# A change to a kernel

A Trainium2 kernel in raw Bass. Each change is traced through the code before it is run; then its result is given, and at the end why.

## The inputs

From the reference program:

~~~python
D_MODEL = 1024
BATCH = 1
SEQ = 512
DEPTH = 2
DEC_BATCH = 8
DEC_SEQ = 4
PAST_LEN = 512
PAGE_SIZE = 128
N_MIXERS = 2
N_ATTN_LAYERS = (DEPTH + 1) // 2
N_REC_LAYERS = DEPTH // 2
N_HEADS = 16
HEAD_DIM = D_MODEL // N_HEADS
KV_GROUPS = 2
HEADS_PER_GROUP = N_HEADS // KV_GROUPS
CMP_BLOCK = 32
CMP_STRIDE = 16
CMP_HIDDEN = 256
SEL_BLOCK = 64
SEL_TOPK = 16
WINDOW = 512
Q_BLOCK = 64
NSA_Q_COLS = N_HEADS * HEAD_DIM
NSA_KV_COLS = 6 * KV_GROUPS * HEAD_DIM
NSA_IN_COLS = NSA_Q_COLS + NSA_KV_COLS + 3 * N_HEADS
ATTN_SCALE = HEAD_DIM ** -0.5
FORCE_SCORE = 1e6
NEG_INF = -1e30
D_RNN = D_MODEL
RG_BLOCKS = 4
RG_BLOCK_DIM = D_RNN // RG_BLOCKS
RG_CONV = 4
RG_C = 8.0
D_FF = 3 * D_MODEL
FFN_CONV = 3
D_PLE = 256
ALPHA = (2 * DEPTH) ** 0.25
BETA = (8 * DEPTH) ** -0.25
LN_EPS = 1e-5
kernel_name = 'nsa_rglru_convffn_hybrid_step'
~~~

The reference program's inputs, by name, type and shape:

~~~text
x_prompt: float32 [1, 512, 1024]
x_sample: float32 [8, 4, 1024]
cache_nsa_kv: float32 [1, 40, 128, 4, 2, 64]
cache_nsa_win: float32 [1, 8, 512, 2, 2, 64]
state_rglru_h: float32 [1, 8, 1024]
state_rglru_conv: float32 [1, 8, 3, 1024]
state_ffn_conv: float32 [2, 8, 2, 6144]
page_table: int32 [8, 4]
p_prompt: float32 [2, 1, 512, 256]
p_sample: float32 [2, 8, 4, 256]
nsa_w_in: float32 [1, 1024, 1840]
nsa_w_out: float32 [1, 1024, 1024]
nsa_cmp_pe: float32 [1, 2, 32, 64]
nsa_cmp_w1: float32 [1, 2, 32, 64, 256]
nsa_cmp_b1: float32 [1, 2, 256]
nsa_cmp_w2: float32 [1, 2, 256, 64]
rg_w_in: float32 [1, 1024, 2048]
rg_conv_w: float32 [1, 4, 1024]
rg_conv_b: float32 [1, 1024]
rg_gate_a_w: float32 [1, 4, 256, 256]
rg_gate_a_b: float32 [1, 1024]
rg_gate_x_w: float32 [1, 4, 256, 256]
rg_gate_x_b: float32 [1, 1024]
rg_lambda: float32 [1, 1024]
rg_w_out: float32 [1, 1024, 1024]
ffn_w_up: float32 [2, 1024, 6144]
ffn_conv_w: float32 [2, 3, 6144]
ffn_conv_b: float32 [2, 6144]
ffn_w_down: float32 [2, 3072, 1024]
ln_mix_g: float32 [2, 1024]
ln_mix_b: float32 [2, 1024]
ln_ffn_g: float32 [2, 1024]
ln_ffn_b: float32 [2, 1024]
ple_w_proj: float32 [2, 256, 1024]
ple_w_gate: float32 [2, 1024, 1024]
~~~

## The kernel

This version passes the check below. Parts that the changes do not touch are left out, as marked.

~~~python
from contextlib import ExitStack
import numpy as np
import concourse.bass as bass
from concourse import mybir
F32 = mybir.dt.float32
F32R = mybir.dt.float32r
BF16 = mybir.dt.bfloat16
I32 = mybir.dt.int32
ALU = mybir.AluOpType
ACT = mybir.ActivationFunctionType
AX_X = mybir.AxisListType.X
P = 128
D = 1024
KT = D // P
SEQ = 512
NB, NS = 8, 4
HALF = 272
HP = 256
TOK = 2 * HALF
DW = HALF + 2
EARLY = 3
HD = 64
# ... lines 23 to 31 left out
CH = KT * P
OPW = 4624
# ... lines 34 to 67 left out
RAWS, SLOTS, AHEAD = 2, 4, 3
def taken(o):
    return TAKER[o], sum(1 for t in TAKER[:o + 1] if t == TAKER[o])
# ... lines 71 to 79 left out
U = 2 + SEQ + NB * 6
UO = U - 2
UR = 3 + SEQ + NB * 7
URO = UR - 3
def build(nc, a, outs):
    ctx = ExitStack()
    with ctx:
        def sb(name, cols, dt=F32, parts=P):
            return ctx.enter_context(nc.sbuf_tensor(name, [parts, cols], dt))
        def sem(name):
            return ctx.enter_context(nc.semaphore(name))
        RAW = sb("RAW", RAWS * CH)
        RING_AT = nc.sbuf_base
        RAW_AT = RING_AT - 4 * RAWS * CH
        HI, LO = sb("HI", SLOTS * CH, F32R), sb("LO", SLOTS * CH, F32R)
        XH, XL = sb("XH", OPW, F32R), sb("XL", OPW, F32R)
        GH, GL = sb("GH", OPW, F32R), sb("GL", OPW, F32R)
        X_AT = nc.sbuf_base
        GL_AT = X_AT - 4 * OPW
        GH_AT = GL_AT - 4 * OPW
        X = sb("X", KT * TOK)
# ... lines 101 to 109 left out
        ARENA_AT = nc.sbuf_base
        ARENA = sb("ARENA", NA)
        def over(name, base, col, cols):
            return nc.alloc_sbuf_tensor_at(name, [P, cols], F32R, offset=base + 4 * col)[:, :]
        PS = ctx.enter_context(nc.psum_tensor("PS", [P, 8, 512], F32))
        def carve(at, sizes):
            views = []
            for n in sizes:
                views.append(ARENA[:, at:at + n])
# ... lines 119 to 131 stand in the diff
        (PB,), _ = carve(at, [2048])
        QF = X[:, 0:NJ * SEQ].rearrange("p (j t) -> p j t", j=NJ)
        QS2 = [t[:, 0:NJ * SEQ].rearrange("p (j t) -> p j t", j=NJ) for t in (GH, GL)]
        PCH = [GH[:, 4096:4608], over("PCH1", ARENA_AT, at + 2048, 512)]
        PCL = [[GL[:, 4096:4352], GL[:, 4352:4608]], [over("PCL1", X_AT, 4096, 256), XH[:, 4352:4608]]]
        def shares(name, base, col, kts):
            return over(name, base, col, 2 * kts * 512).rearrange("p (r k q) -> p r k q", r=2, k=kts)
        PTSH = [shares("PTSH0", RING_AT, 4096, 2), shares("PTSH1", RING_AT, 0, 4)]
        PTSL = [shares("PTSL0", RING_AT, 6144, 2), shares("PTSL1", X_AT, 0, 4)]
        CACHE1 = [nc.alloc_sbuf_tensor_at(name, [P, 4096], F32, offset=base)[:, :]
                  for name, base in (("SEL1", GH_AT), ("WIN1", GL_AT))]
        KEPT = [[CACHE[:, 0:4096], CACHE[:, 4096:8192]], CACHE1]
        def kept(hb, r):
            return KEPT[hb][r].rearrange("p (b n c) -> p b n c", b=4, n=PAGES)
        PT2 = [t.rearrange("p (r k) -> p r k", r=2) for t in (XPR, KR)]
        OS2 = [VH_[:, 0:P], VH_[:, P:2 * P]]
        OTMP = VH_[:, 512:704]
        PTM2 = [KT4[:, 1024 + 384 * e:1408 + 384 * e].rearrange("p (r q) -> p r q", r=3) for e in range(2)]
        PMS2 = [KT4[:, 512 * e:512 * e + 512] for e in range(2)]
        (PP, SQ, RS, LT, PRAW), at_ln = carve(0, [KT * TOK, 2 * TOK, TOK, 2 * TOK, 2 * TOK])
        (EXT, CV, G1, PR, ST, CS), _ = carve(at_ln, [4 * U, 4 * U, U, TOK, 48 * 16, 48 * 18])
        (MP, XS4, DELTA), _ = carve(16160, [TOK, TOK, TOK])
        SQ8 = [PP[:, k * TOK:(k + 1) * TOK] for k in range(KT)]
        EV = (SQ[:, 0:TOK], SQ[:, TOK:2 * TOK])
        XSUM_ = LT[:, TOK:2 * TOK]
        (REC, RR, VV, REXT, RCV, RTM, LAST), _ = carve(0, [KT * TOK, KT * TOK, KT * TOK, 2 * UR, UR, 2 * TOK, 8 * 36])
        def t3(ap, n=KT):
            return ap.rearrange("p (k t) -> p k t", k=n)
        X3, PP3, REC3, RR3, VV3 = t3(X[:, :]), t3(PP), t3(REC), t3(RR), t3(VV)
        XH3, XL3 = t3(XH[:, 0:KT * TOK]), t3(XL[:, 0:KT * TOK])
        GH3, GL3 = t3(GH[:, 0:KT * TOK]), t3(GL[:, 0:KT * TOK])
        OPERANDS = ((XH, XL, XH3, XL3), (GH, GL, GH3, GL3))
        def with_params(buf):
            return buf[:, 0:KT * 2 * DW].rearrange("p (k h t) -> p k h t", k=KT, h=2)
# ... lines 166 to 171 left out
        def cached(op, b, gg):
            at = op[:, :].rearrange("p (m c) -> p m c", m=8)[:, :, gg * 256 + 32 * b:gg * 256 + 32 * b + 32]
            return at.rearrange("p m (n c) -> p n m c", n=PAGES)
# ... lines 175 to 193 left out
        kv_out, qk_hi, qk_lo, vcz_clear = sem("kv_out"), sem("qk_hi"), sem("qk_lo"), sem("vcz_clear")
        pc_scaled = sem("pc_scaled")
        ps_ready = sem("ps_ready")
        win_landed = sem("win_landed")
        hid_sum, hid_ready, w2_done, w2_took = sem("hid_sum"), sem("hid_ready"), sem("w2_done"), sem("w2_took")
# ... lines 199 to 204 stand in the diff
        o_ready, ot_done, ot_hi, ot_lo = sem("o_ready"), sem("ot_done"), sem("ot_hi"), sem("ot_lo")
        mean_done, sq_ready, var_done = sem("mean_done"), sem("sq_ready"), sem("var_done")
        shift_done, shift_took, d_pool, d_dve = sem("shift_done"), sem("shift_took"), sem("d_pool"), sem("d_dve")
        dg_hi, dg_lo, gb_ready, ev_ready = sem("dg_hi"), sem("dg_lo"), sem("gb_ready"), sem("ev_ready")
# ... lines 209 to 218 left out
        IN_COUNT = {name: 8 * n for n, name in enumerate(("x", "ln1_0", "x1", "ln1_1"))}
# ... lines 220 to 224 left out
        def group(n):
            m = (n % 8) // 2
            return (3 - n // 8 if n % 2 else n // 8), 4 * (m // 2), m % 2
        def unit(u):
            i, j0, gg = group(u // 4)
# ... lines 230 to 248 left out
        def scores_of(u, r=None):
            w = P * (unit(u)[0] + 1)
            if narrow(u):
                both = PS[:, 2 * (u % 2), 0:2 * w].rearrange("p (r k) -> p r k", r=2)
# ... lines 253 to 261 stand in the diff
            return x[64 * gg:64 * gg + 64, j:j + 4, c0:c0 + P]
        def side_by_side(dst, u, r):
            at = dst[:, :, 0:unit(u)[0] + 1, (u % 4) * P:(u % 4 + 1) * P]
            return at if r is None else at[:, r]
# ... lines 266 to 282 left out
        def maxima(v):
            at = 208 + 24 * (v % 2)
            return SMALL[:, at:at + 3], SMALL[:, at + 4:at + 6], SMALL[:, at + 8:at + 13], SMALL[:, at + 16:at + 19]
# ... lines 286 to 320 left out
        def split_lo(dve, c, t=None):
            s = c % SLOTS
            dve.wait_ge(hi_ready, dyn(c + 1, t, 24))
            nc.vector.tensor_tensor(LO[:, s * CH:(s + 1) * CH], RAW[:, (c % RAWS) * CH:(c % RAWS + 1) * CH],
                                    HI[:, s * CH:(s + 1) * CH].bitcast(F32), ALU.subtract).then_inc(lo_ready, 1)
# ... lines 326 to 336 left out
        def _(sp):
# ... lines 338 to 366 left out
        def _(pool):
# ... lines 368 to 411 left out
            pool.dma_start(outs["kcmp"], KR).then_inc(kv_out, 16)
            pool.dma_start(outs["kt4"], KT4).then_inc(kv_out, 16)
            pool.dma_start(outs["ks"], KS).then_inc(out_dma, 16)
# ... lines 415 to 422 left out
            for h in range(2):
                pool.dma_start(GS[:, h * 6:h * 6 + 6], gsc[h]).then_inc(gate_dma, 16)
# ... lines 425 to 437 left out
            pool.wait_ge(kv_out, 32)
# ... lines 439 to 441 left out
            for u in range(64):
# ... lines 443 to 445 left out
                for r in range(2):
# ... lines 447 to 449 left out
                    g.tensor_scalar(pr, pr, SMALL[:, c:c + 1], GT[:, g0:g0 + 1], ALU.mult, ALU.mult).then_inc(ps_ready, 1)
            pool.wait_ge(s_done, 64)
            load_cache(1)
            pool.wait_ge(pv_done, 16)
            pool.dma_start(X[:, :], a["x"]).then_inc(x_back, 16)
            g.memset(SMALL[:, 502:503], 0.0).then_inc(phase_end, 1)
            def tail(layer, ph):
# ... lines 457 to 464 left out
                for t in range(3):
                    for n in range(16):
# ... lines 467 to 478 left out
                        g.tensor_copy(CS[:, 144 * t + 18 * f:144 * t + 18 * f + 2], e[:, SEQ:SEQ + 2]).then_inc(pool_chain, 1)
# ... lines 480 to 489 left out
            def shift(idx):
                pool.wait_ge(shift_took, idx + 1)
                for k in range(POOL_D):
                    pool.wait_ge(xs_ready, 7 * idx + max(k, 1))
                    g.tensor_tensor(X3[:, k, :], X3[:, k, :], MP, ALU.subtract).then_inc(d_pool, 1)
            def affine(idx, gn, bn, layer):
                for k in range(KT):
                    pool.wait_ge(n_ready, 8 * idx + k + 1)
                    g.tensor_scalar(X3[:, k, :], X3[:, k, :], par(f"{gn}{layer}", k), par(f"{bn}{layer}", k),
                                    ALU.mult, ALU.add).then_inc(ln_out, 1)
# ... lines 500 to 513 left out
        def _(act):
# ... lines 515 to 518 left out
            for k in range(KT):
                act.wait_ge(x_landed[k // 2], 16)
                s.activation(XH3[:, k, :], X3[:, k, :], ACT.Copy).then_inc(in_hi, 1)
# ... lines 522 to 542 left out
            for n in range(15):
                act.wait_ge(tile_done, n + 1)
                o = banks(n)
                if n < 2:
                    for h in range(2):
                        dst = KR[:, n * 512:(n + 1) * 512].rearrange("p (r m h c) -> p h c m r", r=2, m=8, h=2)
                        chain.did(s.activation(dst[:, h], o[:, h, 0:HP].rearrange("p (c m r) -> p c m r", m=8, r=2),
                                               ACT.Copy))
                elif n < 6:
                    at = {2: 0, 3: 2, 4: 1, 5: 3}[n] * SEQ
                    chain.did(s.activation(KT4[:, at:at + SEQ].rearrange("p (h t) -> p h t", h=2),
# ... lines 554 to 556 left out
                else:
# ... lines 558 to 562 left out
                    qs = QS.rearrange("p (h b j s) -> p h b j s", h=2, b=4, j=NJ)
                    s.activation(qs[:, :, :, j, :], o[:, :, HP:HALF].rearrange("p h (b s) -> p h b s", b=4),
                                 ACT.Copy, scale=SCALE).then_inc(act_took, 1)
                if n < 6:
                    s.activation(KS[:, n * 32:(n + 1) * 32].rearrange("p (h t) -> p h t", h=2), o[:, :, HP:HALF],
# ... lines 568 to 578 left out
            for n in range(8):
# ... lines 580 to 588 left out
                else:
                    act.wait_ge(hid_sum, n // 2 + 1)
                    bt = SMALL[:, 8 + n // 2:9 + n // 2]
                    hs = HS[:, hh * 512:(hh + 1) * 512].rearrange("p (r c) -> p r c", c=32)[:, :, 0:NC]
# ... lines 593 to 596 left out
                if n == 3:
                    act.wait_ge(tr_done, 1)
                    chain.did(s.activation(KC, PS[:, 4, 0:256], ACT.Copy))
                    for gg in range(2):
                        for x in range(2):
# ... lines 602 to 608 stand in the diff
                    act.wait_ge(lo_ready, C0["w_out"])
                    for gg in range(2):
                        for x in range(2):
                            s.activation(KKH[64 * x:64 * x + 64, gg, :], KT4[64 * gg:64 * gg + 64, 0:1024],
                                         ACT.Copy).then_inc(qk_hi, 1)
                if n in (4, 6):
                    for j in range(2 * n - 8, 2 * n - 4, 2):
                        for gg in range(2):
                            rows = slice(64 * gg, 64 * gg + 64)
                            s.activation(QS2[gg][rows, j:j + 2, :], QF[rows, j:j + 2, :], ACT.Copy).then_inc(qk_hi, 1)
                if n == 7:
                    act.wait_ge(w2_done, 2)
                    vm = VM[0:32, :].rearrange("p (h c) -> p h c", h=2)
# ... lines 622 to 628 stand in the diff
                    ins.then_inc(w2_took, 1)
            act.wait_ge(tr_done, 2)
            for r in (32, 64):
                ins = s.activation(VM[r:r + 4, :].rearrange("p (h c) -> p h c", h=2),
# ... lines 633 to 650 left out
            def cmp_exp(c):
                act.wait_ge(sc_masked, c + 1)
                s.activation(SC, SC, ACT.Exp).then_inc(pc_ready, 1)
            def cmp_hi_part(c):
# ... lines 655 to 669 stand in the diff
                    s.activation(side_by_side(PTSH[n % 2], u, r), block_of(u, r, m), ACT.Copy).then_inc(pt_act, 1)
                if u in CMP_TRANS_AT:
                    cmp_hi_part(CMP_TRANS_AT[u])
                if u < 62:
# ... lines 674 to 680 stand in the diff
                nm, _, sm, _ = maxima(v)
                act.wait_ge(negmax_ready, u + 1)
                act.wait_ge(pt_done, blocks_done(62 + v) if v < 2 else transposed(u - 1))
                for r in range(2):
# ... lines 685 to 690 left out
            def sample_copy(v):
                act.wait_ge(pt_done, transposed(65 + v))
                if v >= 2:
                    act.wait_ge(pv_done, 16 + v - 1)
                s.activation(PT2[v % 2][:, 1, :], PS[:, 5, :], ACT.Copy).then_inc(pt_act, 1)
            def sample_out_hi(hb):
                act.wait_ge(ot_done, hb + 1)
                xo = XH3[:, :, hb * HALF + HP:(hb + 1) * HALF].rearrange("p j (b s) -> p b j s", b=4)
                s.activation(xo, sample_out(hb).rearrange("p (b j s) -> p b j s", b=4, j=NJ), ACT.Copy).then_inc(ot_hi, 1)
# ... lines 700 to 702 left out
            act.wait_ge(pv_done, 16)
# ... lines 704 to 714 left out
            act.wait_ge(ot_hi, 18)
            s.activation(SMALL[:, 509:510], SMALL[:, 1:2], ACT.Copy).then_inc(phase_end, 1)
            def d_wait(eng, idx, k):
                eng.wait_ge(d_pool, POOL_D * idx + min(k + 1, POOL_D))
                if k >= POOL_D:
                    eng.wait_ge(d_dve, (KT - POOL_D) * idx + k - POOL_D + 1)
            def centred(idx, o0, layer=None):
# ... lines 722 to 727 left out
                for k in range(KT):
# ... lines 729 to 744 left out
            def tail(layer):
                if layer == 0:
                    s.activation(SMALL[:, 508:509], SMALL[:, 1:2], ACT.Copy).then_inc(mid_hi, 1)
                ah, _, ah3, _ = OPERANDS[layer]
                _, _, bh3, _ = OPERANDS[1 - layer]
# ... lines 750 to 773 left out
                hi = lambda k: normal_hi(2 * layer, k, ah3, in_hi)
# ... lines 775 to 803 left out
                s.activation(ah[:, 0:2 * TOK], PRAW, ACT.Copy).then_inc(ph_ready, 1)
# ... lines 805 to 819 left out
                for k in range(KT):
# ... lines 821 to 827 left out
                    if layer == 0:
                        act.wait_ge(y_ready, k + 1)
                        s.activation(XH3[:, k, :], X3[:, k, :], ACT.Copy).then_inc(in_hi, 1)
# ... lines 831 to 884 left out
        def _(dve):
# ... lines 886 to 888 left out
            def sub_lo(dst, full, hi, s):
                return v.tensor_tensor(dst, full, hi.bitcast(F32), ALU.subtract).then_inc(s, 1)
# ... lines 891 to 909 left out
            def cmp_lo_prompt(kv, hi, dst, piece):
                dve.wait_ge(cs_hi, piece + 1)
                view = lambda t: t[:, :].rearrange("p (m c) -> p m c", m=8)[:, :, 512:OPR]
                for gg in range(2):
                    cols = slice(gg * 32, gg * 32 + 32)
                    chain.did(v.tensor_tensor(view(dst)[:, :, cols],
                                              XPR[:, kv * 512 + gg * 256:kv * 512 + gg * 256 + 256]
                                              .rearrange("p (m c) -> p m c", m=8),
                                              view(hi)[:, :, cols].bitcast(F32), ALU.subtract))
                v.tensor_tensor(view(dst)[:, :, 64:66], par("pe", kv * 16, 16).rearrange("p (m c) -> p m c", m=8),
                                view(hi)[:, :, 64:66].bitcast(F32), ALU.subtract).then_inc(cs_lo, 1)
# ... lines 921 to 931 left out
            chain.did(v.memset(HS[:, :], 0.0))
            chain.did(v.memset(HPR[:, :], 0.0))
            chain.sync()
            def q_lo(at):
                for j in range(at, at + 4, 2):
                    for gg in range(2):
                        dve.wait_ge(qk_hi, 4 + j + gg + 1)
                        rows, other = slice(64 * gg, 64 * gg + 64), slice(64 - 64 * gg, 128 - 64 * gg)
                        sub_lo(QS2[gg][other, j:j + 2, :], QF[rows, j:j + 2, :], QS2[gg][rows, j:j + 2, :], qk_lo)
            for n in range(8):
# ... lines 942 to 944 left out
                if n % 2:
# ... lines 946 to 951 left out
                    chain.did(v.tensor_tensor(rows(HS[:, hh * 512:hh * 512 + CUT])[:, :, 0:NC],
                                              rows(AT[:, 0:CUT])[:, :, 0:NC],
                                              rows(PS[:, b, 0:CUT])[:, :, 1:32], ALU.add))
                    chain.did(v.tensor_tensor(rows(HS[:, hh * 512 + CUT:(hh + 1) * 512])[:, :, 0:NC],
                                              rows(AT[:, CUT:512])[:, :, 0:NC],
                                              rows(PS[:, b + 1, 0:512 - CUT])[:, :, 1:32], ALU.add))
                    chain.did(v.tensor_tensor(rows(HPR[:, hh * 64:(hh + 1) * 64])[:, :, 0:NC],
                                              rows(AT[:, 512:576])[:, :, 0:NC],
                                              rows(PS[:, b + 1, 512 - CUT:576 - CUT])[:, :, 1:32], ALU.add))
                    bt = SMALL[:, 8 + n // 2:9 + n // 2]
                    chain.did(v.tensor_tensor(bt, AT[:, 576:577], PS[:, b + 1, 577 - CUT:578 - CUT], ALU.add))
                    chain.sync()
                    v.tensor_tensor(bt, bt, par("cmp_b1", n // 2), ALU.add).then_inc(hid_sum, 1)
# ... lines 965 to 967 left out
                if n == 3:
                    dve.wait_ge(w2_took, 1)
                    for gg in range(2):
                        rows = slice(64 * gg, 64 * gg + 64)
                        for x in range(2):
                            v.tensor_tensor(KCD[64 * x:64 * x + 64, 1, gg, :], PS[rows, 5, 0:32],
# ... lines 974 to 981 stand in the diff
                        rows = slice(64 * gg, 64 * gg + 64)
                        for x in range(2):
                            sub_lo(KKL[64 * x:64 * x + 64, gg, :], KT4[rows, 0:1024], KKH[rows, gg, :], qk_lo)
                    dve.wait_ge(qk_lo, 13)
                    v.tensor_copy(VCZ, ZERO.to_broadcast([P, 512])).then_inc(vcz_clear, 1)
# ... lines 987 to 995 stand in the diff
            v.tensor_scalar(g0, g0, SMALL[:, 0:1], None, ALU.mult).then_inc(phase_end, 1)
            at_phase(dve, 1)
            SCL = SMALL[:, 168:174]
            P4 = PB.rearrange("p (u r k) -> p u r k", u=2, r=2)
# ... lines 1000 to 1009 left out
            def cmp_mask(c):
# ... lines 1011 to 1014 left out
                chain.did(v.tensor_tensor(sc3, PS[:, 6 + c % 2, :].rearrange("p (h c) -> p h c", c=32),
                                          CMASK[:, 32 * i:32 * i + 32].unsqueeze(1).to_broadcast([P, 16, 32]), ALU.add))
# ... lines 1017 to 1020 left out
                v.tensor_tensor(sc3, sc3, mx.unsqueeze(2).to_broadcast([P, 16, 32]), ALU.subtract)\
                    .then_inc(sc_masked, 1)
            def cmp_scale(c):
# ... lines 1024 to 1026 left out
                chain.did(v.tensor_reduce(sm, sc3, AX_X, ALU.add))
# ... lines 1028 to 1030 left out
                chain.did(v.tensor_tensor(sm, sm, GT[:, 48 * i:48 * i + 48].rearrange("p (h r) -> p h r", r=3)[:, :, 0],
# ... lines 1032 to 1034 left out
            def cmp_lo_part(c):
                m = CMP_BLOCK_AT[c]
                dve.wait_ge(pt_act, m + 1)
                for jq in range(2):
                    cols = slice(256 * jq, 256 * jq + 256)
                    ins = v.tensor_tensor(PCL[c % 2][jq], PS[:, 4 + m % 2, cols], PCH[c % 2][:, cols].bitcast(F32),
                                          ALU.subtract)
# ... lines 1042 to 1050 stand in the diff
            cmp_scale(0)
            one_over_sum(0)
            one_over_sum(1)
# ... lines 1054 to 1059 stand in the diff
                for m, r in blocks_of(u):
                    dve.wait_ge(pt_act, m + 1)
                    sub_lo(side_by_side(PTSL[n % 2], u, r), block_of(u, r, m), side_by_side(PTSH[n % 2], u, r), pt_dve)
                if u in CMP_TRANS_AT:
                    cmp_lo_part(CMP_TRANS_AT[u])
                if u < 62:
                    one_over_sum(u + 2)
                if u in CMP_MASK_AT:
# ... lines 1068 to 1074 stand in the diff
            chain.sync()
            def sample_max(x):
                u = 64 + x
                nm, nm2, _, _ = maxima(x)
# ... lines 1079 to 1083 left out
                chain.did(v.tensor_tensor(w0, w0, SMASK[:, 4:8], ALU.add))
                chain.did(v.tensor_copy(pms[:, 0:32], mb[:, 0:32]))
                for r in (1, 2):
                    chain.did(v.tensor_tensor(fresh(pms, r), mb[:, 32 * r:32 * r + 4], SMASK[:, 0:4], ALU.add))
# ... lines 1088 to 1095 left out
            def sample_copy(x):
                dve.wait_ge(pt_done, transposed(65 + x))
                if x >= 2:
                    dve.wait_ge(pv_done, 16 + x - 1)
                chain.did(v.tensor_copy(PTM2[x % 2][0:96], probs_t()))
                v.tensor_copy(PT2[x % 2][:, 0, :], PS[:, 4, :]).then_inc(pt_dve, 1)
            def sample_scales(x):
                _, _, sums, sc = maxima(x)
                dve.wait_ge(p_ready, 65 + x)
                chain.did(v.tensor_tensor(sums[:, 1:3], sums[:, 1:3], sums[:, 3:5], ALU.add))
# ... lines 1106 to 1110 left out
                chain.did(v.tensor_tensor(sc, sc, GS[:, 3 * x:3 * x + 3], ALU.mult))
            def sample_sum(x):
                hb, gg = x // 2, x % 2
                _, _, _, sc = maxima(x)
                dve.wait_ge(pv_done, 16 + x + 1)
                o3 = OTMP.rearrange("p (r d) -> p r d", r=3)
                chain.sync()
                chain.did(v.tensor_tensor(o3, cached_sums(x), sc.unsqueeze(2).to_broadcast([P, 3, HD]), ALU.mult))
                chain.sync()
                os = OS2[hb][:, gg * HD:(gg + 1) * HD]
                chain.did(v.tensor_tensor(os, o3[:, 0, :], o3[:, 1, :], ALU.add))
                chain.sync()
                v.tensor_tensor(os, os, o3[:, 2, :], ALU.add).then_inc(o_ready, 1)
                dve.wait_ge(o_ready, x + 1)
            def sample_out_lo(hb):
                dve.wait_ge(ot_hi, 16 + hb + 1)
                xo = lambda t: t[:, :, hb * HALF + HP:(hb + 1) * HALF].rearrange("p j (b s) -> p b j s", b=4)
                sub_lo(xo(XL3), sample_out(hb).rearrange("p (b j s) -> p b j s", b=4, j=NJ), xo(XH3), ot_lo)
# ... lines 1129 to 1153 left out
            def residual(o, k, scale):
                dve.wait_ge(tile_done, o + 1)
                dve.wait_ge(dve_took, taken(o)[1] - 1)
                v.scalar_tensor_tensor(out=halves(X3[:, k, :]), in0=halves(X3[:, k, :]), scalar=scale,
                                       in1=banks(o), op0=ALU.mult, op1=ALU.add).then_inc(dve_took, 1)
            def param_columns(layer):
                bh, bl = OPERANDS[1 - layer][0:2]
                for i, name in enumerate(("ln_mg", "ln_mb")):
# ... lines 1162 to 1165 left out
                    v.tensor_tensor(col(bl), src, col(bh).bitcast(F32), ALU.subtract).then_inc(gb_ready, 1)
            def centred(idx, o0, scale, layer=None):
                def total(k):
# ... lines 1169 to 1172 left out
                    v.tensor_tensor(XS4 if k == 3 else XSUM_, before, X3[:, k, :], ALU.add).then_inc(xs_ready, 1)
                def centre(k):
                    dve.wait_ge(shift_took, idx + 1)
                    dve.wait_ge(xs_ready, 7 * idx + k)
                    v.tensor_tensor(X3[:, k, :], X3[:, k, :], MP, ALU.subtract).then_inc(d_dve, 1)
                def lo(k):
                    if layer is not None:
                        hi, lo = (with_params(t)[:, k, :, 0:HALF] for t in OPERANDS[1 - layer][0:2])
                        dve.wait_ge(dg_hi, KT * layer + k + 1)
                        v.scalar_tensor_tensor(out=lo, in0=halves(X3[:, k, :]), scalar=par(f"ln_mg{layer}", k),
                                               in1=hi.bitcast(F32), op0=ALU.mult, op1=ALU.subtract).then_inc(dg_lo, 1)
                def pair(p):
                    dve.wait_ge(sq_ready, 8 * idx + 2 * p + 2)
                    v.tensor_tensor(SQ8[2 * p], SQ8[2 * p], SQ8[2 * p + 1], ALU.add).then_inc(pair_ready, 1)
# ... lines 1187 to 1207 left out
                v.scalar_tensor_tensor(out=halves(LT[:, 0:TOK]), in0=PS[:, 6:8, 0:HALF], scalar=EPS, in1=halves(tmp),
                                       op0=ALU.add, op1=ALU.subtract).then_inc(v_ready, 1)
                dve.wait_ge(d_pool, POOL_D * (idx + 1))
                for k in range(KT):
                    if k >= POOL_D:
                        dve.wait_ge(d_dve, (KT - POOL_D) * idx + k - POOL_D + 1)
# ... lines 1214 to 1227 left out
            def lo_part(k, outh, outl, sem_h, h0, sem_l):
                dve.wait_ge(sem_h, h0 + k + 1)
                sub_lo(outl[:, k, :], X3[:, k, :], outh[:, k, :], sem_l)
            def seqs(ap):
                return ap[:, SEQ + 2:U].rearrange("p (h b c) -> p h b c", h=2, b=4)[:, :, :, 0:4]
            def tail(layer):
                _, _, ah3, al3 = OPERANDS[layer]
                ah, al = OPERANDS[layer][0:2]
                _, _, bh3, bl3 = OPERANDS[1 - layer]
# ... lines 1237 to 1260 left out
                lo = lambda k: lo_part(k, ah3, al3, in_hi, IN_COUNT[f"ln1_{layer}"], in_lo)
# ... lines 1262 to 1275 left out
                def taps(m):
# ... lines 1277 to 1283 left out
                    v.scalar_tensor_tensor(out=cv, in0=e[:, 2:2 + UO], scalar=CWS[:, 4 * (n % 4) + 2:4 * (n % 4) + 3],
                                           in1=cv, op0=ALU.mult, op1=ALU.add).then_inc(ext_free, 1)
# ... lines 1286 to 1325 left out
                for k in range(KT):
# ... lines 1327 to 1331 left out
                    v.tensor_tensor(X3[:, k, :], X3[:, k, :], PP3[:, k, :], ALU.add).then_inc(y_ready, 1)
# ... lines 1333 to 1424 left out
            for n in range(8):
# ... lines 1426 to 1431 left out
                v.tensor_tensor_scan(REC3[:, n, HALF:HALF + HP], RR3[:, n, HALF:HALF + HP], VV3[:, n, HALF:HALF + HP],
                                     REC3[:, n, HP - 1:HP], ALU.mult, ALU.add).then_inc(h_ready, 1)
# ... lines 1434 to 1465 left out
        def _(pe):
            mm, tr = nc.tensor.matmul, nc.tensor.transpose
            def wt(ring, c, k):
                at = (c % SLOTS) * CH + k * P
# ... lines 1470 to 1529 left out
            pe.wait_ge(qk_lo, 5)
            for b in range(NB):
                for gg in range(2):
                    for hh in range(2):
                        mm(PS[0:32, 6 + b // 4, (b % 4) * P + gg * HD:(b % 4) * P + gg * HD + HD],
                           HS[:, hh * 512 + gg * 256 + b * 32:hh * 512 + gg * 256 + b * 32 + 32],
                           W2[:, 128 + hh * 64:128 + hh * 64 + 64], start=hh == 0, stop=hh == 1)
            for r in range(4):
                for gg in range(2):
                    for hh in range(2):
                        ins = mm(PS[32 * r:32 * r + 32, 5, gg * HD:gg * HD + HD],
# ... lines 1541 to 1545 left out
            pe.wait_ge(qk_lo, 21)
            for r, (row, tl) in enumerate(((32, 3), (64, 5))):
                for b in range(NB):
                    ins = mm(PS[row:row + 4, 4 + 2 * r + b // 4, (b % 4) * P:(b % 4 + 1) * P],
                             KS[:, tl * 32 + 4 * b:tl * 32 + 4 * b + 4], IDENT[:, :], start=True, stop=True)
# ... lines 1551 to 1553 left out
            def scores(u):
# ... lines 1555 to 1557 left out
                at = scores_of(u)
                if u >= 2:
                    pe.wait_ge(p_ready, u - 1)
                for r in (slice(0, 2),) if narrow(u) else (0, 1):
                    k4 = lambda t: t[:, gg, :].rearrange("p (r k) -> p r k", r=2)[:, r, 0:w]
                    mask = DMASK[:, :].unsqueeze(1).to_broadcast([P, 2, P]) if narrow(u) else DMASK[:, :]
                    mm(at[:, r, :], q, k4(KKH), start=True, stop=False)
                    mm(at[:, r, :], q, k4(KKL), start=False, stop=False)
                    ins = mm(at[:, r, w - P:w], DIAG[:, :], mask, start=False, stop=True)
                ins.then_inc(s_done, 1)
            def trans(u, r, m):
                for x, rr in enumerate((0, 1) if r is None else (r,)):
                    kts = unit(u)[0] + 1
                    for kt in range(kts):
                        at = (x * kts + kt) * P
                        ins = tr(PS[:, 4 + m % 2, at:at + P], P4[:, u % 2, rr, kt * P:(kt + 1) * P], IDENT[:, :])
                return ins
            def cmp_scores(c):
                i = CMP_BLOCKS[c]
                for j in range(NJ):
                    for gg in range(2):
                        for x in range(2):
                            ins = mm(PS[:, 6 + c % 2, 64 * j + 32 * gg:64 * j + 32 * gg + 32],
# ... lines 1581 to 1586 left out
                for n in range(4):
                    ins = tr(PS[:, 4 + m % 2, n * P:(n + 1) * P], SC[:, n * P:(n + 1) * P], IDENT[:, :])
                ins.then_inc(pt_done, 1)
            def cmp_values(n):
# ... lines 1591 to 1617 stand in the diff
                return QS[64 * gg:64 * gg + 64, 32 * (4 * hb + bb):32 * (4 * hb + bb) + 32]
            def cached_scores(hb):
                pe.wait_ge(cache_landed[hb], 16 * (20 - 4 * hb))
                if hb:
                    pe.wait_ge(win_landed, 64)
                pe.wait_ge(p_ready, 64 + 2 * hb)
                for r in range(2):
                    for bb in range(4):
                        for gg in range(2):
                            mm(PS[32 * bb:32 * bb + 32, 2 * gg + r, :].rearrange("p (n c) -> p n c", n=PAGES),
                               query(hb, gg, bb), kept(hb, r)[64 * gg:64 * gg + 64, bb, :, 0:P], start=True, stop=True)
            def other_scores(x):
                hb, gg = x // 2, x % 2
                rows = slice(64 * gg, 64 * gg + 64)
                for bb in range(4):
                    b = 4 * hb + bb
                    mm(small_scores(x)[32 * bb:32 * bb + 32, 0:32], query(hb, gg, bb), KC[rows, 32 * b:32 * b + 32],
                       start=True, stop=True)
                for r in range(2):
                    for bb in range(4):
                        at = (2 + 2 * r) * 32 + 4 * (4 * hb + bb)
                        ins = mm(small_scores(x)[32 * bb:32 * bb + 32, 32 * (r + 1):32 * (r + 1) + 4], query(hb, gg, bb),
                                 KS[rows, at:at + 4], start=True, stop=True)
                ins.then_inc(s_done, 1)
            def sample_trans(x):
# ... lines 1643 to 1646 left out
                for r in range(2):
                    for kt in range(4):
                        tr(PS[:, 4 + r, kt * P:(kt + 1) * P], P4[:, u % 2, r, kt * P:(kt + 1) * P], IDENT[:, :])
# ... lines 1650 to 1652 left out
            def sample_values(x):
# ... lines 1654 to 1659 left out
                seqs = [(slice(32 * bb, 32 * bb + 32), slice((4 * hb + bb) * P + gg * HD, (4 * hb + bb) * P + gg * HD + HD))
                        for bb in range(4)]
                for r in range(3):
                    for out, cols in seqs:
                        ins = mm(cached_sums(x)[out, r, :], ptm[0:96, r, out], VM[0:96, cols], start=True, stop=r == 0)
                    if r:
                        for n in range(PAGES):
                            for bb, (out, cols) in enumerate(seqs):
                                ins = mm(cached_sums(x)[out, r, :], PT2[x % 2][:, r - 1, n * P + 32 * bb:n * P + 32 * bb + 32],
                                         kept(hb, r - 1)[:, bb, n, P + gg * HD:P + gg * HD + HD], start=False, stop=n == PAGES - 1)
                ins.then_inc(pv_done, 1)
# ... lines 1671 to 1677 left out
            for u in range(64):
# ... lines 1679 to 1684 left out
                        pe.wait_ge(pt_dve, m - 1)
                    trans(u, r, m).then_inc(pt_done, 1)
                if u in CMP_TRANS_AT:
                    cmp_trans(CMP_TRANS_AT[u])
# ... lines 1689 to 1704 stand in the diff
            sample_trans(1)
            cached_scores(1)
            pe.wait_ge(pt_dve, transposed(66))
            other_scores(2)
# ... lines 1709 to 1717 left out
            pe.wait_ge(ot_lo, 18)
            def stat(bank, src, first, last):
                for h in range(2):
                    ins = mm(PS[:, bank + h, 0:HALF], ONES[:, :], src[:, h * HALF:(h + 1) * HALF], start=first, stop=last)
# ... lines 1722 to 1741 left out
            for n in range(8):
                tile(O0["w_out"] + n, C0["w_out"] + n, range(KT), XH3, XL3, 0)
                beside(0, n)
            def tail(layer):
# ... lines 1746 to 1750 left out
                for t in range(3):
                    for n in range(16):
                        m = 24 * t + n
                        if m < EARLY:
                            tile(base + m, c0 + m, range(KT), with_params(bh), with_params(bl), 0, width=DW,
                                 each=(lambda k: pe.wait_ge(dg_lo, KT * layer + k + 1)) if n == 0 else None)
# ... lines 1757 to 1767 left out
                pc, po = C0[f"proj{layer}"], O0[f"proj{layer}"]
# ... lines 1769 to 1900 left out
~~~

## The check

Each version is built for the chip and then run in the instruction-level simulator with its race detector on. The run must end, and the outputs must be finite and agree with the reference within bounds. A version can fail by a data race, a semaphore race, a deadlock, NaN or inf, wrong values, a read of memory that it has not written, or a refusal by the build. The simulator fills memory that was never written with NaN and refuses most reads of bytes that still belong to an earlier tile.

## Change 1, to the kernel above

~~~diff
--- before.py
+++ after.py
@@ -119,13 +119,15 @@
                 at += n
             assert at <= NA, (at, NA)
             return views, at
-        sizes = [8192, 1024, 192, 256, 256, 192, 16, 128, 2048, 1024, 1024, 1024]
-        (CACHE, VM, KS, QS, KC, GT, GS, _, KT4, KR, XPR, VH_), at = carve(0, sizes)
+        sizes = [8192, 1024, 192, 256, 256, 192, 16, 128, 1024, 1024, 2048, 1024]
+        (CACHE, VM, KS, QS, KC, GT, GS, _, KR, XPR, KT4, VH_), at = carve(0, sizes)
         (W2, AT, HS, HPR, GTC), _ = carve(at, [256, 578, 1024, 128, TOK])
-        at_kcz, at_kt4 = sum(sizes[:7]), sum(sizes[:8])
+        at_kcz, at_kr, at_kt4 = sum(sizes[:7]), sum(sizes[:8]), sum(sizes[:10])
         KKH = over("KKH", RAW_AT, 0, 2048).rearrange("p (g k) -> p g k", g=2)
-        KKL = over("KKL", ARENA_AT, at_kt4 + 2048, 2048).rearrange("p (g k) -> p g k", g=2)
-        VH, VL = over("VH", ARENA_AT, at_kt4 + 4096, 1024), over("VL", ARENA_AT, at_kt4 + 1024, 1024)
+        KKL = over("KKL", ARENA_AT, at_kr, 2048).rearrange("p (g k) -> p g k", g=2)
+        VHL = over("VHL", ARENA_AT, at_kt4 + 1024, 2048)
+        VH16, VL16 = (VHL.rearrange("p (b x d) -> p b x d", b=16, x=2)[:, :, x, :] for x in range(2))
+        OSUM = [HS[0:64, 0:512], HS[:, 512:1024]]
         SC, ZERO = KT4[:, 0:512], SMALL[:, 499:500]
         VCZ = over("VCZ", ARENA_AT, at_kt4 + 512, 512)
         KCD = over("KCD", ARENA_AT, at_kcz, 128).rearrange("p (x g c) -> p x g c", x=2, g=2)
@@ -199,6 +201,7 @@
         tr_done, tr_took = sem("tr_done"), sem("tr_took")
         out_dma, gate_dma = sem("out_dma"), sem("gate_dma")
         sc_done, sc_masked, pc_ready = sem("sc_done"), sem("sc_masked"), sem("pc_ready")
+        op_took, os_ready = sem("op_took"), sem("os_ready")
         s_done, negmax_ready, p_ready = sem("s_done"), sem("negmax_ready"), sem("p_ready")
         c_ready = sem("c_ready")
         pt_done, pt_act, pt_dve, pv_done = sem("pt_done"), sem("pt_act"), sem("pt_dve"), sem("pv_done")
@@ -253,9 +256,11 @@
             else:
                 both = PS[:, 2 * (u % 2):2 * (u % 2) + 2, 0:w]
             return both if r is None else both[:, r, :]
-        def sums_of(n):
+        def sums_of(n, x):
+            return PS[64 * x:64 * x + 64, 6 + n % 2, :]
+        def merged(n):
             gg = group(n)[2]
-            return PS[64 * gg:64 * gg + 64, 6 + n % 2, :].rearrange("p (j t) -> p j t", j=4)
+            return OSUM[1][64 * gg:64 * gg + 64, :].rearrange("p (j t) -> p j t", j=4)
         def heads_of(x, n):
             i, j, gg = group(n)
             c0 = (i // 2) * HALF + P * (i % 2)
@@ -602,7 +607,7 @@
                             chain.did(s.activation(KCD[64 * x:64 * x + 64, 0, gg, :], PS[64 * gg:64 * gg + 64, 5, 0:32],
                                                    ACT.Copy))
                     s.activation(GT, PS[:, 5, 64:256], ACT.Copy).then_inc(w2_took, 1)
-                    s.activation(VH.rearrange("p (h c) -> p h c", h=2), PS[:, 6:8, :], ACT.Copy).then_inc(tr_took, 1)
+                    s.activation(VH16, PS[:, 6:8, :].rearrange("p h (b d) -> p (h b) d", d=HD), ACT.Copy).then_inc(tr_took, 1)
                 if n == 4:
                     act.wait_ge(kv_out, 32)
                     act.wait_ge(cs_lo, 4)
@@ -622,7 +627,7 @@
                     chain.did(s.activation(vm, PS[0:32, 6:8, :], ACT.Copy))
                     act.wait_ge(vcz_clear, 1)
                     for r in range(4):
-                        ins = s.activation(VCZ[32 * r:32 * r + 32, 64 * r:64 * r + 64],
+                        ins = s.activation(VCZ[32 * r:32 * r + 32, P * r:P * r + HD],
                                            PS[32 * r:32 * r + 32, 5, 64 * (r % 2):64 * (r % 2) + 64], ACT.Copy)
                         if r < 3:
                             chain.did(ins)
@@ -655,15 +660,22 @@
                 m = CMP_BLOCK_AT[c]
                 act.wait_ge(pt_done, m + 1)
                 s.activation(PCH[c % 2], PS[:, 4 + m % 2, :], ACT.Copy).then_inc(pt_act, 1)
+            def out_low_part(n):
+                act.wait_ge(pv_done, n + 1)
+                if n:
+                    act.wait_ge(os_ready, n)
+                s.activation(OSUM[0], sums_of(n, 1), ACT.Copy).then_inc(op_took, 1)
             def out_hi(n):
-                act.wait_ge(pv_done, n + 1)
-                s.activation(heads_of(XH3, n), sums_of(n), ACT.Copy).then_inc(ot_hi, 1)
+                act.wait_ge(os_ready, n + 1)
+                s.activation(heads_of(XH3, n), merged(n), ACT.Copy).then_inc(ot_hi, 1)
             cmp_exp(0)
             exps(0)
             exps(1)
             for u in range(64):
                 n = u // 4
                 if u % 4 == 0 and n >= 2:
+                    out_low_part(n - 2)
+                if u % 4 == 1 and n >= 2:
                     out_hi(n - 2)
                 for m, r in blocks_of(u):
                     act.wait_ge(pt_done, m + 1)
@@ -674,7 +686,9 @@
                     exps(u + 2)
                 if u in CMP_MASK_AT:
                     cmp_exp(CMP_MASK_AT[u])
+            out_low_part(14)
             out_hi(14)
+            out_low_part(15)
             out_hi(15)
             def sample_exps(v):
                 u = 64 + v
@@ -974,8 +988,7 @@
                                             KCD[rows, 0, gg, :].bitcast(F32), ALU.subtract).then_inc(qk_lo, 1)
                     dve.wait_ge(tr_took, 1)
                     dve.wait_ge(kv_out, 32)
-                    hv = lambda ap: ap.rearrange("p (h c) -> p h c", h=2)
-                    sub_lo(hv(VL), PS[:, 6:8, :], hv(VH), qk_lo)
+                    sub_lo(VL16, PS[:, 6:8, :].rearrange("p h (b d) -> p (h b) d", d=HD), VH16, qk_lo)
                 if n == 5:
                     dve.wait_ge(qk_hi, 4)
                     for gg in range(2):
@@ -987,9 +1000,9 @@
             q_lo(4)
             dve.wait_ge(w2_took, 2)
             for r in range(4):
-                v.tensor_tensor(VCZ[32 * r:32 * r + 32, 256 + 64 * r:320 + 64 * r],
+                v.tensor_tensor(VCZ[32 * r:32 * r + 32, P * r + HD:P * r + P],
                                 PS[32 * r:32 * r + 32, 5, 64 * (r % 2):64 * (r % 2) + 64],
-                                VCZ[32 * r:32 * r + 32, 64 * r:64 * r + 64].bitcast(F32), ALU.subtract).then_inc(qk_lo, 1)
+                                VCZ[32 * r:32 * r + 32, P * r:P * r + HD].bitcast(F32), ALU.subtract).then_inc(qk_lo, 1)
             dve.wait_ge(consts_ready, 1)
             g0 = GT[:, 0:48].rearrange("p (h r) -> p h r", r=3)[:, :, 0:1]
             dve.wait_ge(dve_took, 4)
@@ -1042,9 +1055,16 @@
                     if jq == 0:
                         chain.did(ins)
                 ins.then_inc(pt_dve, 1)
+            def out_sum(n):
+                gg = group(n)[2]
+                dve.wait_ge(op_took, n + 1)
+                if n:
+                    dve.wait_ge(ot_hi, n)
+                    dve.wait_ge(ot_lo, n)
+                v.tensor_tensor(OSUM[1][64 * gg:64 * gg + 64, :], sums_of(n, 0), OSUM[0], ALU.add).then_inc(os_ready, 1)
             def out_lo(n):
                 dve.wait_ge(ot_hi, n + 1)
-                sub_lo(heads_of(XL3, n), sums_of(n), heads_of(XH3, n), ot_lo)
+                sub_lo(heads_of(XL3, n), merged(n), heads_of(XH3, n), ot_lo)
             cmp_mask(0)
             neg_max(0)
             neg_max(1)
@@ -1054,6 +1074,8 @@
             for u in range(64):
                 n = u // 4
                 if u % 4 == 0 and n >= 2:
+                    out_sum(n - 2)
+                if u % 4 == 1 and n >= 2:
                     out_lo(n - 2)
                 if u < 62:
                     neg_max(u + 2)
@@ -1068,7 +1090,9 @@
                     cmp_mask(CMP_MASK_AT[u])
                 if u in CMP_SCALE_AT:
                     cmp_scale(CMP_SCALE_AT[u])
+            out_sum(14)
             out_lo(14)
+            out_sum(15)
             out_lo(15)
             for e in range(2):
                 chain.did(v.memset(PMS2[e], 0.0))
@@ -1591,27 +1615,28 @@
                 c = 2 * (n // 8) + n % 2
                 pe.wait_ge(pt_dve, CMP_BLOCK_AT[c] + 1)
                 if n >= 2:
-                    pe.wait_ge(ot_lo, n - 1)
+                    pe.wait_ge(os_ready, n - 1)
                 if n in (6, 7):
                     pe.wait_ge(sc_masked, n - 3)
-                jq = group(n)[1] // 4
+                jq, gg = group(n)[1] // 4, group(n)[2]
                 at = PS[:, 6 + n % 2, :].rearrange("p (b e t) -> p b e t", b=2, e=2)
                 hi, lo = PCH[c % 2][:, 256 * jq:256 * jq + 256], PCL[c % 2][jq]
                 for e in range(2):
-                    for m, (v0, pc) in enumerate(((0, hi), (256, hi), (0, lo))):
-                        mm(at[:, :, e, :], VCZ[:, v0 + P * e:v0 + P * e + P],
+                    v0 = P * (2 * e + gg)
+                    for m, pc in enumerate((hi, lo)):
+                        mm(at[:, :, e, :], VCZ[:, v0:v0 + P],
                            pc.rearrange("p (b t) -> p b t", b=2), start=m == 0 and e == 0, stop=False)
             def values(n, quarter):
-                at = PS[:, 6 + n % 2, :]
+                at, gg = PS[:, 6 + n % 2, :], group(n)[2]
                 blocks = [(r, kt) for r in range(2) for kt in range(group(n)[0] + 1)]
                 lo, hi = len(blocks) * quarter // 4, len(blocks) * (quarter + 1) // 4
                 if quarter == 0:
                     pe.wait_ge(pt_dve, blocks_done(4 * n + 3))
                 for x in range(lo, hi):
                     r, kt = blocks[x]
-                    vs = slice(r * SEQ + kt * P, r * SEQ + kt * P + P)
-                    for m, (vv, pt) in enumerate(((VH, PTSH[n % 2]), (VL, PTSH[n % 2]), (VH, PTSL[n % 2]))):
-                        ins = mm(at, vv[:, vs], pt[:, r, kt, :], start=False, stop=x == len(blocks) - 1 and m == 2)
+                    v0 = P * (2 * (4 * r + kt) + gg)
+                    for m, pt in enumerate((PTSH[n % 2], PTSL[n % 2])):
+                        ins = mm(at, VHL[:, v0:v0 + P], pt[:, r, kt, :], start=False, stop=x == len(blocks) - 1 and m == 1)
                 if quarter == 3:
                     ins.then_inc(pv_done, 1)
             def query(hb, gg, bb):
@@ -1689,16 +1714,16 @@
                 if n:
                     values(n - 1, u % 4)
                 if u in CMP_SCORES_AT:
-                    pe.wait_ge(ot_lo, n - 1)
+                    pe.wait_ge(os_ready, n - 1)
                     cmp_scores(CMP_SCORES_AT[u])
                 if u % 4 == 3:
                     cmp_values(n)
             cached_scores(0)
             for quarter in range(4):
                 values(15, quarter)
-            pe.wait_ge(ot_lo, 15)
+            pe.wait_ge(os_ready, 15)
             other_scores(0)
-            pe.wait_ge(ot_lo, 16)
+            pe.wait_ge(os_ready, 16)
             other_scores(1)
             sample_trans(0)
             sample_values(0)
~~~

### Trace

1. Hunks in order.
   - Carve: the order becomes KR, XPR, KT4, VH_. KKL moves to `at_kr`. VH and VL become one 2048-column VHL at `at_kt4 + 1024`, viewed as VH16 and VL16. New `OSUM` lies in HS.
   - Two semaphores, `op_took` and `os_ready`.
   - `sums_of(n, x)` picks a 64-partition half of bank 6 + n%2; `merged(n)` reads OSUM[1].
   - ACT n == 3: the hi values go to VH16.
   - ACT n == 7: VCZ hi goes to columns 128r..128r+63.
   - ACT unit loop: `out_low_part`, and `out_hi` one unit later.
   - DVE: VL16, VCZ lo at 128r+64, `out_sum`, and `out_lo` one unit later.
   - PE: two products instead of three, stationary [hi | lo]; bank waits move from `ot_lo` to `os_ready`.

2. Carve arithmetic. The widths before index 7 sum to 8192+1024+192+256+256+192+16 = 10128, so `at_kr` = 10256 and `at_kt4` = 10256+2048 = 12304. KKL covers 10256..12303, which is exactly KR and XPR. KT4 is 12304..14351 and VH_ is 14352..15375. VCZ is 12816..13327, inside KT4[512:1024]. VHL is 13328..15375: KT4[1024:2048] and then all of VH_. The total is unchanged, so `at` = 15376. The pieces join correctly and no space grows.

3. Who else owns VHL's bytes when they are first written? Previously VH lay wholly in VH_, and only VL lay in KT4[1024:2048]. Now VH16 strides through both: block b sits at columns 128b..128b+63, so blocks 0..7 fall in KT4[1024:2048]. The Pool queue issues `pool.dma_start(outs["kt4"], KT4).then_inc(kv_out, 16)`, which reads all 2048 columns. DVE guards its own write with `dve.wait_ge(kv_out, 32)`. ACT's write at n == 3 follows `act.wait_ge(tr_done, 1)`, and its `act.wait_ge(kv_out, 32)` stands only in the n == 4 branch, after that write. The printed branch holds no other wait. `tr_done` is a PE count and says nothing printed about the DMA having read its source. As the Trainium skill's DMA page puts it, only the completion count tells that a transfer has finished. So ACT may overwrite KT4[1024:2048] while the DMA still reads it. Some left-out PE lines before the transposes could in principle wait on `kv_out`; nothing printed shows that. This is an unordered read and write.

4. Does the strided destination itself work? `PS[:, 6:8, :].rearrange("p h (b d) -> p (h b) d", d=HD)` gives 16 blocks of 64, since two adjacent banks merge at step 64. VH16 is [128, 16, 64]. The shapes agree, and DVE subtracts with the same views. Block index is 8r' + 2kt + gg for half r' and tile kt; `values` uses `v0 = P * (2 * (4 * r + kt) + gg)`, so block 2(4r+kt)+gg. For r=1, kt=3, gg=1 that is 15. This closes.

5. VCZ. Hi for r goes to 128r..128r+63 on rows 32r, lo to 128r+64..128r+127. `cmp_values` takes `v0 = P * (2 * e + gg)`: e=1, gg=0 gives 256, which is r=2. Previously columns P*e held r = 2e and 2e+1 side by side, so gg chose within the pair. The mapping agrees. `VCZ` is cleared first under `vcz_clear`, so the zeros of other rows remain.

6. Algebra. Stationary [hi | lo] times share hi and share lo puts V_hi·P in partitions 0..63 and V_lo·P in 64..127. `out_sum` adds them. The small lo·lo term is extra and harmless. Start flags: the first product e=0, m=0 starts the bank; e=1 lands on other columns whose bits are then clear and overwrites. `stop` at the last block with m == 1 is right. Closed.

7. Operands of `out_sum`: one PSUM input, `sums_of(n, 0)` at partition 0, one SBUF input, OSUM[0] at partition 0, output at partition 64gg. One PSUM input is within the rule. `out_low_part` copies PSUM 64..127 to SBUF 0..63 on ACT. Both are legal.

8. Does anything else live in OSUM's bytes during the unit loop? `(W2, AT, HS, HPR, GTC), _ = carve(at, [256, 578, 1024, 128, TOK])` puts HS at `at`+834..`at`+1857. The next line, `(PB,), _ = carve(at, [2048])`, starts at the same `at`, because the second result was thrown away. So PB covers `at`..`at`+2047 and contains all of HS. PB is `P4 = PB.rearrange("p (u r k) -> p u r k", u=2, r=2)`, the probabilities that `trans` reads throughout the loop. HS was free only because its earlier use ends before P4 starts.

9. Real trip. P4 slot 1, r=0 is PB columns 1024..1535; OSUM[0] is 834..1345 on partitions 0..63; OSUM[1] is 1346..1857. At u = 8 (n = 2) ACT runs `out_low_part(0)`. Before that, trip u = 7 ran `exps(9)`. Unit 9 is group 2, i = 0, so `trans` reads P4 slot 1 columns 1024..1151 for r=0. Those lie inside OSUM[0]. PE's read of them waits for scaled probabilities, not for `op_took`; ACT's copy waits on `pv_done`, not on unit 9's transpose. The Pool scaling under `ps_ready` also touches unit 9's rows without an order against the copy. Therefore the write is unordered with the consumers, and where it lands first the probabilities of unit 9 are replaced by partial sums.

10. A middle trip. Group 3 has i = 3, so w = 512 and all four P4 parts are live. `out_sum(1)` at u = 12 writes 1346..1857 while unit 13's probabilities sit in slot 1, columns 1024..2047. This is the same collision, every group up to n = 13. The sample phase uses P4 again, `P4[:, u % 2, r, ...]`, but only after the sums of n = 14 and 15 are done.

11. Handshake counts. ACT `out_low_part(n)` waits `os_ready` n, DVE `out_sum(n)` waits `op_took` n+1, `ot_hi` n and `ot_lo` n, and `out_hi` waits `os_ready` n+1. For n=0: pv_done 1, op_took 1, os_ready 1, ot_hi 1, ot_lo 1. For n=15: the tail runs low 14, hi 14, low 15, hi 15 on ACT and the matching four on DVE. No cycle. PE reuses bank 6 for n=2 after `os_ready` 1, which follows both readers. Closed.

12. Weighing. Two places leave accesses to the same SBUF bytes unordered: the VH16 write against the `kt4` output DMA, met first, and OSUM against PB, which rests wholly on printed carve lines. The second would also give wrong values, but the race detector should meet a conflict first. The forecast is failure by a data race, with wrong values as the next possibility.

Verdict before the run: it fails with a data race (chance of passing: 3 in 100).

### Result

The version failed with a data race.

~~~text
RaceCondition: Single-core race (core 0)
WRITE(VHL_51) without proper synchronization with prior op READ(ARENA) that updates kv_out to 32, but this WRITE only waited on kv_out >= 0. The prior op is SDMA packets on SWDGE queue 0 (qPoolDynamic) engines 0,1,2,3,4,5,6,7,8,9,10,11,12,13,14,15 (#45 on engine 0).
Prior Instruction I-696 :  PL DMACopy out=[dt.float32@out_kt4_set:[[2048, 128], [1, 2048]]] in=[dt.float32@ARENA_set+12304:[[18096, 128], [1, 2048]]] queue=qPoolDynamic mode=Copy oob_is_err=True cce_op=AluOpType.bypass single_packet=False ant_dge_precooked=False  update:S[kv_out]+=16
Current Instruction I-2643 : ACT Activation out=[dt.float32r@VHL_51_set:[[2048, 128], [128, 16], [1, 64]]] in=[dt.float32@PS_set+3072:[[4096, 128], [1, 1024]], 0, 1, 0] func=ActivationFunctionType.Copy  update:S[tr_took]++1
~~~

## Trying a fix

Step 3 found it: the copy into `VH16` (`VHL_51`, I-2643) writes half of its blocks into `KT4[1024:2048]`, which the `outs["kt4"]` DMA (I-696, ARENA column 12304) reads, without waiting for `kv_out` 32. Steps 8 to 10's `OSUM` inside `PB` needs new bytes as well.

~~~diff
--- before.py
+++ after.py
@@ -128,5 +128,4 @@
         VHL = over("VHL", ARENA_AT, at_kt4 + 1024, 2048)
         VH16, VL16 = (VHL.rearrange("p (b x d) -> p b x d", b=16, x=2)[:, :, x, :] for x in range(2))
-        OSUM = [HS[0:64, 0:512], HS[:, 512:1024]]
         SC, ZERO = KT4[:, 0:512], SMALL[:, 499:500]
         VCZ = over("VCZ", ARENA_AT, at_kt4 + 512, 512)
@@ -162,4 +161,6 @@
         X3, PP3, REC3, RR3, VV3 = t3(X[:, :]), t3(PP), t3(REC), t3(RR), t3(VV)
         XH3, XL3 = t3(XH[:, 0:KT * TOK]), t3(XL[:, 0:KT * TOK])
+        XHF3, XLF3 = (t3(nc.alloc_sbuf_tensor_at(name, [P, KT * TOK], F32, offset=base)[:, :])
+                      for name, base in (("XHF", GH_AT - 8 * OPW), ("XLF", GH_AT - 4 * OPW)))
         GH3, GL3 = t3(GH[:, 0:KT * TOK]), t3(GL[:, 0:KT * TOK])
         OPERANDS = ((XH, XL, XH3, XL3), (GH, GL, GH3, GL3))
@@ -258,8 +259,7 @@
             return both if r is None else both[:, r, :]
         def sums_of(n, x):
-            return PS[64 * x:64 * x + 64, 6 + n % 2, :]
+            return PS[64 * x:64 * x + 64, 6 + n % 2, :].rearrange("p (j t) -> p j t", j=4)
         def merged(n):
-            gg = group(n)[2]
-            return OSUM[1][64 * gg:64 * gg + 64, :].rearrange("p (j t) -> p j t", j=4)
+            return heads_of(XLF3, n)
         def heads_of(x, n):
             i, j, gg = group(n)
@@ -608,4 +608,5 @@
                                                    ACT.Copy))
                     s.activation(GT, PS[:, 5, 64:256], ACT.Copy).then_inc(w2_took, 1)
+                    act.wait_ge(kv_out, 32)
                     s.activation(VH16, PS[:, 6:8, :].rearrange("p h (b d) -> p (h b) d", d=HD), ACT.Copy).then_inc(tr_took, 1)
                 if n == 4:
@@ -665,5 +666,5 @@
                 if n:
                     act.wait_ge(os_ready, n)
-                s.activation(OSUM[0], sums_of(n, 1), ACT.Copy).then_inc(op_took, 1)
+                s.activation(heads_of(XHF3, n), sums_of(n, 1 - group(n)[2]), ACT.Copy).then_inc(op_took, 1)
             def out_hi(n):
                 act.wait_ge(os_ready, n + 1)
@@ -1062,5 +1063,5 @@
                     dve.wait_ge(ot_hi, n)
                     dve.wait_ge(ot_lo, n)
-                v.tensor_tensor(OSUM[1][64 * gg:64 * gg + 64, :], sums_of(n, 0), OSUM[0], ALU.add).then_inc(os_ready, 1)
+                v.tensor_tensor(merged(n), sums_of(n, gg), heads_of(XHF3, n), ALU.add).then_inc(os_ready, 1)
             def out_lo(n):
                 dve.wait_ge(ot_hi, n + 1)
~~~

The wait orders ACT's write after the DMA, and DVE already needs the same count at that point, so a deadlock is unlikely. One partial sum goes to the group's own XH place and the float32 total to its XL place. `out_hi` and `out_lo` later replace both, so no new space is taken and `PB` stays untouched. The risks are the two aliases, whose offsets assume XH, XL and GH are adjacent, the in-place subtraction, and left-out readers of XH or XL. Chance of passing: 80 in 100.

The patched version passed the check.

The run confirms that the patched version passes the whole check, but not which hunk was needed; it was not run on a chip. The wait cures the reported race, and the moved sums leave `PB` alone. The two-product scheme stays; the ACT copy gives up its freedom to run before the output DMAs end. The move out of HS was not tested alone. The try named left-out readers of XH or XL as a risk; the printed code does not rule them out, and only the passing run speaks against them.

## Why change 1 failed

The deciding rule is the Trainium skill's DMA page: once the completion semaphore's full count has arrived the DMA has finished, and a lesser count of it does not show that.

Before the change VH lay inside VH_, which the `kt4` DMA did not read, and VL's DVE writer had its own wait. For the second fault: two buffers laid over the same bytes need disjoint lifetimes and an order between their conflicting accesses.

On a chip the same pair is unordered, so `kt4` could leave with V values in it; how often is not run.

The trace in hindsight. The forecast was right: a data race, on the pair that step 3 named. Its doubt about left-out PE lines is settled by the message: ACT's write had waited on `kv_out` only to 0.

Step 8's "The next line" is wrong as worded, since other statements stand between the two carves; none of them changes `at`. The overlap of OSUM with PB in steps 8 to 10 holds when recounted. The lack of order on the PE and Pool side in step 9 rests partly on left-out waits, and that fault was never run alone. The patched version does not have it: the sums lie in the group's own places in XH and XL.

To carry over. When a re-carve moves a buffer onto bytes that an outgoing DMA reads, check that every engine that writes the buffer is ordered after that DMA's completion before its first write, for example by its own wait on the full count; a wait on another engine does not by itself cover it unless the writer is in turn ordered after that engine past that point, and a wait in a later branch does not cover it.
